# A change to a kernel

A Trainium2 kernel in Tile. Each change is traced through the code before it is run; then its result is given, and at the end why.

## The inputs

From the reference program:

~~~python
D_MODEL = 2048
BATCH = 1
SEQ = 512
DEPTH = 1
RW_HEADS = 16
RW_HEAD = 64
RW_DIM = RW_HEADS * RW_HEAD
DECAY_LORA = 96
ICLR_LORA = 96
GATE_LORA = 256
GN_EPS = 64e-5
ATT_HEADS = 16
ATT_KV_HEADS = 4
ATT_GROUP = ATT_HEADS // ATT_KV_HEADS
ATT_HEAD = 64
ATT_Q_DIM = ATT_HEADS * ATT_HEAD
ATT_KV_DIM = ATT_KV_HEADS * ATT_HEAD
WINDOW = 128
BLOCK = 128
D_FF = 5632
CONV_W = 3
RMS_EPS = 1e-6
NEG_BIG = -1e30
RW_SHIFT_COLS = 3 * RW_DIM + DECAY_LORA + ICLR_LORA + GATE_LORA
ATT_COLS = ATT_Q_DIM + 2 * ATT_KV_DIM
GATE_COLS = 2 * D_MODEL
IN_COLS = RW_SHIFT_COLS + ATT_COLS + GATE_COLS
kernel_name = "hybrid_rwkv7_swa_gated_convffn"
_drawn_inputs = setup_inputs
def setup_inputs(seed: int = 0) -> dict:
    key = jax.random.key(seed)
    ks = jax.random.split(key, 26)
    f32 = jnp.float32
    L = DEPTH
    nrm = lambda k, shape, s: jax.random.normal(k, shape, f32) * s
    return {
        "x": nrm(ks[0], (BATCH, SEQ, D_MODEL), 1.0),
        "norm1_g": 1.0 + nrm(ks[1], (L, D_MODEL), 0.02),
        "w_in": nrm(ks[2], (L, D_MODEL, IN_COLS), D_MODEL ** -0.5),
        "rw_mu": jax.random.uniform(ks[3], (L, RW_SHIFT_COLS), f32),
        "rw_w0": jax.random.uniform(ks[4], (L, RW_DIM), f32, -6.0, -1.0),
        "rw_w2": nrm(ks[5], (L, DECAY_LORA, RW_DIM), 0.1 * DECAY_LORA ** -0.5),
        "rw_a0": nrm(ks[6], (L, RW_DIM), 0.5),
        "rw_a2": nrm(ks[7], (L, ICLR_LORA, RW_DIM), ICLR_LORA ** -0.5),
        "rw_g2": nrm(ks[8], (L, GATE_LORA, RW_DIM), GATE_LORA ** -0.5),
        "rw_k_k": 0.85 + nrm(ks[9], (L, RW_DIM), 0.02),
        "rw_k_a": 1.0 + nrm(ks[10], (L, RW_DIM), 0.02),
        "rw_r_k": nrm(ks[11], (L, RW_HEADS, RW_HEAD), 0.1),
        "rw_gn_w": 1.0 + nrm(ks[12], (L, RW_DIM), 0.02),
        "rw_gn_b": nrm(ks[13], (L, RW_DIM), 0.02),
        "q_norm_g": 1.0 + nrm(ks[14], (L, ATT_HEAD), 0.02),
        "k_norm_g": 1.0 + nrm(ks[15], (L, ATT_HEAD), 0.02),
        "attn_sinks": nrm(ks[16], (L, ATT_HEADS), 0.5),
        "w_branch": nrm(ks[17], (L, RW_DIM + ATT_Q_DIM, D_MODEL), RW_DIM ** -0.5),
        "w_out": nrm(ks[18], (L, D_MODEL, D_MODEL), D_MODEL ** -0.5),
        "norm2_g": 1.0 + nrm(ks[19], (L, D_MODEL), 0.02),
        "w_up": nrm(ks[20], (L, D_MODEL, 2 * D_FF), D_MODEL ** -0.5),
        "conv_w": nrm(ks[21], (L, CONV_W, 2 * D_FF), CONV_W ** -0.5),
        "conv_b": nrm(ks[22], (L, 2 * D_FF), 0.02),
        "w_down": nrm(ks[23], (L, D_FF, D_MODEL), D_FF ** -0.5),
    }
def setup_inputs(seed=0):
    import zlib
    import numpy as np
    out = dict(_drawn_inputs(seed))
    spreads = {}
    factors = {'norm1_g': 4.031,
     'rw_w2': 64.0,
     'rw_k_k': 200.0,
     'rw_k_a': 8.0,
     'rw_gn_w': 200.0,
     'rw_gn_b': 200.0,
     'q_norm_g': 200.0,
     'k_norm_g': 200.0,
     'attn_sinks': 31.4,
     'norm2_g': 32.272,
     'conv_b': 32.296}
    for name, (base, spread) in spreads.items():
        noise = np.random.default_rng([zlib.crc32(name.encode()), seed]).standard_normal(out[name].shape)
        drawn = base * np.exp(spread * noise) if base else spread * noise
        out[name] = __import__('jax').numpy.asarray(drawn.astype(out[name].dtype))
    for name, factor in factors.items():
        out[name] = (out[name] * factor).astype(out[name].dtype)
    return out
~~~

## The kernel

This version passes the check below. Parts that the changes do not touch are left out, as marked.

~~~python
from contextlib import ExitStack
import concourse.bass as bass
import concourse.tile as tile
import numpy as np
from concourse import mybir
from concourse._compat import with_exitstack
F32 = mybir.dt.float32
F32R = mybir.dt.float32r
F16 = mybir.dt.float16
I32 = mybir.dt.int32
AF = mybir.ActivationFunctionType
ALU = mybir.AluOpType
AX = mybir.AxisListType
PSUM = bass.MemoryType.PSUM
DRAM = bass.MemoryType.DRAM
P = 128
S = 512
NT = S // P
HD = 64
C = 64
NCH = S // C
BLK = 128
WIN = 128
RMS_EPS = 1e-6
GN_EPS = 64e-5
SQE = float(np.exp(-0.5))
LEVELS = (1, 2, 4, 8, 16, 32)
SG = 4096.0
GATES_PER_PAIR = 3
# ... lines 30 to 54 left out
    def z_tiles(self):
        c = []
        for t in range(self.NKV):
            c += [self.c_ka + t * P, self.c_va + t * P]
        c += [self.c_q + t * P for t in range(self.NQ)]
        c += [self.c_wd, self.c_ad] + [self.c_gd + t * P for t in range(self.GL // P)]
        for p in range(self.NP):
            c += [getattr(self, "c_" + n) + p * P for n in "krv"]
        return c + [self.c_zr + t * P for t in range(2 * self.NK)]
CONST_PARTS = (
# ... lines 65 to 68 left out
CONST_AT = {}
# ... lines 70 to 73 left out
NCONST = _at
def shape_constants():
    out = np.zeros((P, NCONST), np.float32)
    def put(nm, a):
        o, n = CONST_AT[nm]
        out[:, o : o + n] = a
# ... lines 80 to 92 left out
    same = si // C == ti // C
# ... lines 94 to 101 left out
PROWS = {}
def param_rows(d):
    rows, at = {}, 0
    for nm, n in (
        ("mu", 3 * d.NP), ("a0", d.NP), ("k_k", d.NP), ("k_a", d.NP), ("r_k", d.NP), ("gn_w", d.NP),
        ("gn_b", d.NP), ("n1g", d.NK), ("n2g", d.NK), ("mugd", d.GL // P), ("muwd", 1), ("muad", 1),
        ("qg", 1), ("kg", 1),
    ):
        rows[nm] = at
        at += n
    assert at <= P
    return rows
@with_exitstack
def block_kernel(ctx: ExitStack, tc: tile.TileContext, d: Dims, a: dict, out: bass.AP):
    nc = tc.nc
    act, dve, pool, pe, sync = nc.scalar, nc.vector, nc.gpsimd, nc.tensor, nc.sync
    NK, NP, NQ, NKV, NF = d.NK, d.NP, d.NQ, d.NKV, d.NF
    const = ctx.enter_context(tc.tile_pool(name="const", bufs=1))
    dram = ctx.enter_context(tc.tile_pool(name="scratch", bufs=1, space=DRAM))
    o_rw_d = [dram.tile([P, S], F32, name=f"o_rw_d{p}") for p in range(NP)]
    o_at_d = dram.tile([d.QD, S], F32, name="o_at_d")
    gate_d = dram.tile([2 * d.D, S], F32, name="gate_d")
    x1_d = dram.tile([S, d.D], F32, name="x1_d")
    DH = d.D // 2
    NB = {"o": NK // 4, "dn": NF // 4}
    right_d = {w: [dram.tile([7, P, 2, S // 2], F32, name=f"h_{w}{j}") for j in range(n)] for w, n in NB.items()}
    sum_d = {w: {m: [dram.tile([2, P, DH], F32, name=f"{m}_{w}{j}") for j in range(n)] for m in ("s1", "s2", "s3", "s4")}
             for w, n in NB.items()}
    NPRE = 4
    up_d = {(f, n): dram.tile([P, DH], F32, name=f"{n}_u{f}") for f in range(NPRE) for n in ("s3", "s1", "P6", "P3")}
    ident = const.tile([P, P], F32, name="ident")
    sync.dma_start(ident, a["cst"][:, :P])
    ncv = 2 * NF
    par = const.tile([P, P + 4 * ncv], F32, name="par")
    abc = ExitStack()
    cstp = abc.enter_context(tc.tile_pool(name="cstp", bufs=1))
    cst = cstp.tile([P, NCONST - P], F32, name="cst")
    omu = cstp.tile([P, P], F32, name="omu")
    xd = a["x"]
    GF = 4
    BIG = max(NK * S, 4 * GF * S)
    big1 = abc.enter_context(tc.tile_pool(name="big1", bufs=1))
    wp = {"n": 0, "step": 3}
    for nm in ("raw", "hl"):
        wp[nm] = abc.enter_context(tc.tile_pool(name="w" + nm, bufs=4, reuse_waits="tile"))
    xin = ExitStack()
    p0 = xin.enter_context(tc.tile_pool(name="x0", bufs=1))
    xt = [p0.tile([P, d.D], F32, name=f"xi{t}") for t in range(NT)]
    for t in range(NT):
        sync.dma_start(xt[t], xd[t * P : (t + 1) * P])
    K = {nm: cst[:, o - P : o - P + n] for nm, (o, n) in CONST_AT.items() if o}
    PR = param_rows(d)
    pcol = par[:, :P]
    cw = par[:, P:].rearrange("p (j n) -> p j n", j=4)
    sinkb = cstp.tile([P, d.HQ], F32, name="sinkb")
    half = cstp.tile([P, 3, NP], F32, name="half")
    qgs = cstp.tile([P, 1], F32, name="qgs")
    def col(nm, i=0):
        return pcol[:, PR[nm] + i : PR[nm] + i + 1]
    def rsqrt_small(pl, ss, scale, eps, mx=None, tag="rq"):
        n = ss.shape[-1]
        tl = [pl.tile([P, 8], F32, name=f"{tag}{i}", tag=f"{tag}{i}", bufs=2)[:, :n] for i in range(3)]
        v, y, t = tl
        if mx is not None:
            dve.tensor_scalar(v, ss, mx, None, op0=ALU.max)
        else:
            dve.tensor_scalar(v, ss, scale, eps, op0=ALU.mult, op1=ALU.add)
        dve.tensor_scalar(t.bitcast(I32), v.bitcast(I32), 1, None, op0=ALU.logical_shift_right)
        dve.tensor_scalar(y.bitcast(I32), t.bitcast(I32), -1, 0x5F3759DF, op0=ALU.mult, op1=ALU.add)
        dve.tensor_scalar(v, v, -0.5, None, op0=ALU.mult)
        for _ in range(3):
            dve.tensor_tensor(t, y, y, op=ALU.mult)
            dve.tensor_tensor(t, t, v, op=ALU.mult)
            dve.scalar_tensor_tensor(y, t, 1.5, y, op0=ALU.add, op1=ALU.mult)
        return y
    pin = tc.keep_in_program_order
    def free(ins):
        return ins
    def split(hi, lo, src, pin=free):
        pin(act.activation(hi, src, AF.Copy))
        pin(dve.tensor_tensor(lo, src, hi.bitcast(F32) if hi.dtype == F32R else hi, op=ALU.subtract))
    def quarter(w, src, c):
        return sum_d[w][src][c] if isinstance(src, str) else a["w_" + w][src[0], src[1], 2 * c : 2 * c + 2]
    jobs, up_jobs = [], []
    for f in range(NPRE):
        w, t = a["w_up"][f], {n: up_d[f, n] for n in ("s3", "s1", "P6", "P3")}
        up_jobs += [(t["s3"], w[0, 0], w[1, 0]), (t["s1"], w[1, 0], w[1, 1]), (t["P6"], w[0, 0], t["s1"]),
                    (t["P3"], t["P6"], w[0, 1])]
    for w in ("o", "dn"):
        for kinds in (
# ... lines 192 to 194 left out
        ):
            jobs += [(sum_d[w][n][c][q], *(quarter(w, x, c)[q] for x in (first, second)))
                     for c in range(NB[w]) for q in range(2) for n, first, second in kinds]
    def sums_along():
        if not jobs:
            return lambda: None
        dst, first, second = jobs.pop(0)
        pin(sync.dma_start(dst, first, max_dma_last_dim=4096))
        return lambda: pool.dma_start(dst, second, accum_op=ALU.add, max_dma_last_dim=4096)
    def up_sum():
        if up_jobs:
            dst, *parts = up_jobs.pop(0)
            for i, src in enumerate(parts):
                pin(pool.dma_start(dst, src, accum_op=ALU.add if i else ALU.bypass, max_dma_last_dim=4096))
    def load_w(src):
        nk, ncol = src.shape[1:]
        n = nk * ncol
        raw = wp["raw"].tile([P, 512], F32, name="raw", tag="raw")[:, :n].rearrange("p (k c) -> p k c", c=ncol)
        wp["last"] = sync.dma_start(raw, src)
        hi = wp["hl"].tile([P, 512], F32R, name="whi", tag="whi")[:, :n].rearrange("p (k c) -> p k c", c=ncol)
        lo = wp["hl"].tile([P, 512], F32R, name="wlo", tag="wlo")[:, :n].rearrange("p (k c) -> p k c", c=ncol)
        act.activation(hi, raw, AF.Copy)
        dve.tensor_tensor(lo, raw, hi.bitcast(F32), op=ALU.subtract)
        wp["n"] += 1
        if wp["n"] % wp["step"] == 0:
            sums_along()()
        return hi, lo
    def project(acc, src, xhi, xlo, pre=()):
        nk = src.shape[1]
        for k0 in range(0, nk, 4):
            n = min(4, nk - k0)
            whi, wlo = pre[k0 // 4] if k0 // 4 < len(pre) else load_w(src[:, k0 : k0 + n])
            for j in range(n):
                k = k0 + j
                first, last = k == 0, k == nk - 1
                pe.matmul(acc, whi[:, j], xhi[:, k], start=first, stop=False)
                pe.matmul(acc, whi[:, j], xlo[:, k], start=False, stop=False)
                pe.matmul(acc, wlo[:, j], xhi[:, k], start=False, stop=last)
# ... lines 233 to 240 left out
    id16 = cstp.tile([P, P], F16, name="id16")
    def big(pl, nm, tag, dt=F32R):
        return pl.tile([P, BIG], dt, name=nm, tag=tag)
    def by_k(t, n=NK):
        return t[:, : n * S].rearrange("p (k s) -> p k s", s=S)
    pa = ExitStack()
    if True:
# ... lines 248 to 250 left out
        with tc.tile_pool(name="x0_ps", bufs=6, space=PSUM) as ps0:
            ssum = p0.tile([P, NT], F32, name="ssum")
            HT = NT // 2
            for h in range(2):
                for t in range(h * HT, (h + 1) * HT):
                    sq = p0.tile([P, d.D], F32, name="sqx", tag="sqx", bufs=1)
# ... lines 257 to 261 left out
            for h in range(2):
                hs = slice(h * HT * P, (h + 1) * HT * P)
                for k in range(NK):
                    ps = ps0.tile([P, HT * P], F32, name="ps_x", tag="x")
# ... lines 266 to 272 left out
        accp = pa.enter_context(tc.tile_pool(name="accA", bufs=3, space=PSUM, side="right", reuse_waits="tile"))
        def ztile(c0):
            acc = accp.tile([P, S], F32, name="acc", tag="acc")
            project(acc, zt[c0], xhi, xlo, first.pop(c0, ()))
            return acc
        gp = pa.enter_context(tc.tile_pool(name="gate", bufs=1, side="right"))
        gates = list(range(2 * NK))
        def emit_gate():
            if not gates:
                return
            i = gates.pop(0)
            acc = ztile(d.c_zr + i * P)
            g = gp.tile([P, S], F32, name="gt", tag="gt")
            act.activation(g, acc, AF.Tanh, scale=0.5)
            act.dma_start(gate_d[i * P : (i + 1) * P], g)
        def head_stats(ps, sq):
            dst = ps[:, 0 : 2 * NT].rearrange("p (h t) -> p t h", h=2)
            for t in range(NT):
                pe.matmul(dst[:, t], sq[:, t * P : (t + 1) * P], K["sel2"], start=True, stop=True)
        def head_rows(pl, ps, rs, tag="lg", bufs=1):
            pe.transpose(ps[0 : 2 * NT, 0:P], rs, ident)
            sm = pl.tile([2 * NT, P], F32, name="rsT", tag="rsT", bufs=2)
            dve.tensor_copy(sm, ps[0 : 2 * NT, 0:P])
            rd = dram.tile([2 * NT, P], F32, name="rsd", tag="rsd", bufs=4)
            sync.dma_start(rd, sm)
            rb = pl.tile([P, S], F32, name="rsb", tag=tag, bufs=bufs)
            src = rd.rearrange("(h t) c -> h (t c)", h=2)
            for h in range(2):
                sync.dma_start(rb[h * HD : (h + 1) * HD], src[h : h + 1].to_broadcast([HD, S]))
            return rb
        with ExitStack() as pt:
            ap_ = pt.enter_context(tc.tile_pool(name="att", bufs=1, reuse_waits="tile"))
            sps = pt.enter_context(tc.tile_pool(name="sc_ps", bufs=1, space=PSUM, reuse_waits="tile"))
            mps = pt.enter_context(tc.tile_pool(name="mi_ps", bufs=3, space=PSUM, reuse_waits="tile"))
            def small():
                return mps.tile([P, S], F32, name="mi", tag="mi")
            unscaled = []
            def finish():
                if unscaled:
                    dst, z, rb, then = unscaled.pop()
                    pin(dve.tensor_tensor(dst, z, rb, op=ALU.mult))
                    then()
            def qk_norm(acc, gain, dst, then=lambda: None):
                z = ap_.tile([P, S], F32, name="zq", tag="zq", bufs=3)
                dve.tensor_scalar(z, acc, gain, None, op0=ALU.mult)
                sq = ap_.tile([P, S], F32, name="sqq", tag="sqq", bufs=2)
                act.activation(sq, acc, AF.Square)
                ps = small()
                head_stats(ps, sq)
                rs = rsqrt_small(ap_, ps[:, 0 : 2 * NT], 1.0 / HD, RMS_EPS)
                rb = head_rows(ap_, small(), rs, bufs=2)
                finish()
                unscaled.append((dst, z, rb, then))
            NHK = d.KVD // HD
            kd = [ap_.tile([P, S], F32, name=f"kd{h}") for h in range(NHK)]
            vhl = ap_.tile([P, NT, NHK, 2, HD], F32R, name="vhl")
            for t in range(NKV):
                acc = ztile(d.c_ka + t * P)
                kn = ap_.tile([P, S], F32, name="kn", tag="kn", bufs=2)
                def copies(t=t, kn=kn):
                    for h in range(2):
                        for e in range(2):
                            act.dma_start(kd[2 * t + h][e * HD : (e + 1) * HD], kn[h * HD : (h + 1) * HD])
                qk_norm(acc, col("kg"), kn, copies)
                acc = ztile(d.c_va + t * P)
                vf = ap_.tile([P, S], F32, name="vf", tag="zq", bufs=3)
# ... lines 339 to 344 left out
            GQ = d.HQ // NHK
            def queries(g):
                qn = []
                for j in range(GQ // 2):
                    acc = ztile(d.c_q + (g * GQ // 2 + j) * P)
                    q = ap_.tile([P, S], F32, name=f"qn{j}", tag=f"qn{j}", bufs=2)
                    qk_norm(acc, qgs, q)
                    qn.append(q)
                return qn
            nxt = queries(0)
            for g in range(NHK):
# ... lines 356 to 361 left out
                oT = ap_.tile([P, GQ // 2, S], F32, name="oT", tag="oT", bufs=2)
                for n in range(NT):
# ... lines 364 to 366 left out
                    scp = [sps.tile([P, GQ // 2, 2 * BLK], F32, name=f"scp{e}", tag=f"scp{e}") for e in range(2)]
# ... lines 368 to 372 left out
                    sc = ap_.tile([P, GQ, 2 * BLK], F32, name="sc", tag="sc", bufs=2)
                    pr_ = ap_.tile([P, GQ, 2 * BLK], F32, name="pr", tag="pr", bufs=2)
# ... lines 375 to 378 left out
                    st = ap_.tile([P, 4, GQ], F32, name="st", tag="st", bufs=2)
# ... lines 380 to 392 left out
                    phl = [ap_.tile([P, 2, GQ, BLK], F32R, name=f"p{e}", tag=f"p{e}", bufs=2) for e in ("hi", "lo")]
# ... lines 394 to 405 left out
                    ol = ap_.tile([HD, S], F32, name="ol", tag="ol", bufs=2)
# ... lines 407 to 412 left out
        with ExitStack() as pr:
            lp = pr.enter_context(tc.tile_pool(name="lora", bufs=1, reuse_waits="tile"))
            zp_ = pr.enter_context(tc.tile_pool(name="zpad", bufs=1, reuse_waits="tile"))
            bd = pr.enter_context(tc.tile_pool(name="bd", bufs=1, reuse_waits="tile"))
            wk = pr.enter_context(tc.tile_pool(name="wk", bufs=1, reuse_waits="tile"))
            blk = pr.enter_context(tc.tile_pool(name="blk_ps", bufs=3, space=PSUM, reuse_waits="tile"))
            chn = pr.enter_context(tc.tile_pool(name="chn_ps", bufs=1, space=PSUM, reuse_waits="tile"))
            zpads = []
            for i in range(2):
                z = zp_.tile([P, S + 1], F32, name=f"zpad{i}")
                pool.memset(z[:, 0:1], 0.0)
                zpads.append(z)
            def shifted(acc, mucol, dst, i):
                z = zpads[i]
                act.activation(z[:, 1:], acc, AF.Identity, scale=pcol[:, mucol : mucol + 1])
                dve.scalar_tensor_tensor(dst, acc, omu[:, mucol : mucol + 1], z[:, 0:S], op0=ALU.mult, op1=ALU.add)
            def wtile(tag, bufs=1):
                return wk.tile([P, S], F32, name=tag, tag=tag, bufs=bufs)
            def bulk():
                return blk.tile([P, S], F32, name="bulk", tag="bulk")
            NG = d.GL // P
            thw = lp.tile([P, S], F32, name="thw")
            ads = lp.tile([P, 1 + NG, S], F32, name="ads")
# ... lines 436 to 442 left out
            adz = ads[:, 0]
            shifted(acc, PR["muad"], adz, 1)
            if d.AL < P:
                dve.memset(adz[d.AL : P], 0.0)
            for i in range(NG):
                acc = ztile(d.c_gd + i * P)
                t = wtile("lw")
                shifted(acc, PR["mugd"] + i, t, i % 2)
                act.activation(t, t, AF.Tanh, scale=0.5)
                dve.tensor_scalar(ads[:, 1 + i], t, 0.5, 0.5, op0=ALU.mult, op1=ALU.add)
            HV = ((0, C), (C, P))
            BAR = bd.tile([P, NCH, 2, 2, C], F32, name="BAR")
            BX, BKK = (bd.tile([P, NCH, P], F32, name=n) for n in ("BX", "BKK"))
            W2 = bd.tile([P, NCH, 4, C], F32, name="W2")
            AI = bd.tile([P, 2, NCH, P], F16, name="AI")
            BT = bd.tile([P, 2, NCH, P], F16, name="BT")
            AB, SV, UV = (bd.tile([P, NCH, 2, C], F32, name=n) for n in ("AB", "SV", "UV"))
            GY = bd.tile([P, NCH, 2, C], F32, name="GY")
            for h, (lo, hi) in enumerate(HV):
                ol, oh = HV[1 - h]
                pool.memset(BAR[ol:oh, :, h], 0.0)
                pool.memset(BX[lo:hi, :, ol:oh], 0.0)
                pool.memset(SV[lo:hi, 0, h], 0.0)
            Et = bd.tile([P, NCH, C + 1], F32, name="Et")
            pool.memset(Et[:, :, 0:1], 1.0)
            def r3(ap, c=C):
                return ap.rearrange("p (n c) -> p n c", c=c)
            def lora(ps, w, lo, hi):
                for i in range(lo, hi):
                    pe.matmul(ps, w[:, i], ads[:, i], start=i == lo, stop=i == hi - 1)
            def early(p):
                wl = lp.tile([P, 2 + NG, P], F32, name="wl", tag="wl", bufs=2)
                sync.dma_start(wl, a["lora"][p].rearrange("p (k c) -> p k c", c=P))
                w2, ag = wl[:, 0], wl[:, 1:]
                acc = ztile(d.c_k + p * P)
                kz = wtile("kz")
                shifted(acc, PR["mu"] + NP + p, kz, 0)
                kk = wtile("kk")
                dve.tensor_scalar(kk, kz, col("k_k", p), None, op0=ALU.mult)
                sq = wtile("lg")
                act.activation(sq, kk, AF.Square)
                ps = bulk()
                head_stats(ps, sq)
                rs = rsqrt_small(wk, ps[:, 0 : 2 * NT], None, None, mx=1e-24)
                rb = head_rows(wk, bulk(), rs, "lg")
                ps = bulk()
                for t in range(NT):
                    ts = slice(t * P, (t + 1) * P)
                    pe.matmul(ps[:, ts], thw[:, ts], w2, start=True, stop=True)
                lg = wtile("lw")
                act.activation(lg, ps, AF.Tanh, scale=0.5)
                dve.tensor_scalar(lg, lg, 1.0, None, op0=ALU.add)
                ps = bulk()
                for t in range(NT):
                    ts = slice(t * P, (t + 1) * P)
                    pe.matmul(ps[:, ts], lg[:, ts], K["tri"], start=True, stop=True)
                act.activation(Et[:, :, 1:], r3(ps), AF.Exp, scale=-0.5 * SQE)
                Ei = wtile("Ei")
                act.activation(Ei, ps, AF.Exp, scale=0.5 * SQE)
                ps = bulk()
                lora(ps, ag, 0, 1)
                ta = wtile("lw")
                act.activation(ta, ps, AF.Tanh, scale=0.5, bias=half[:, 0, p : p + 1])
                acc = ztile(d.c_r + p * P)
                rz = wtile("rz")
                shifted(acc, PR["mu"] + p, rz, 1)
                acc = ztile(d.c_v + p * P)
                vz = wtile("vz", 2)
                shifted(acc, PR["mu"] + 2 * NP + p, vz, 0)
                k2 = wtile("k2")
                dve.tensor_scalar(k2, ta, half[:, 1, p : p + 1], half[:, 2, p : p + 1], op0=ALU.mult, op1=ALU.add)
                dve.tensor_tensor(k2, k2, kz, op=ALU.mult)
                dve.tensor_scalar(ta, ta, 0.5, 0.5, op0=ALU.mult, op1=ALU.add)
                kb = kz
                pin(dve.tensor_tensor(kk, kk, rb, op=ALU.mult))
                dve.tensor_tensor(kb, kk, ta, op=ALU.mult)
                rk = wtile("lw")
                dve.scalar_tensor_tensor(rk, rz, col("r_k", p), k2, op0=ALU.mult, op1=ALU.mult)
                ps = bulk()
                pe.matmul(ps, K["bo"], rk, start=True, stop=True)
                bon = wtile("bon", 2)
                dve.tensor_tensor(bon, vz, ps, op=ALU.mult)
                return ag, Ei, kk, kb, k2, rz, vz, bon
            def late(p, st):
                ag, Ei, kk, kb, k2, rz, vz, bon = st
                Eex, Ein = Et[:, :, 0:C], Et[:, :, 1:]
                kb3, k23, Ei3, kk3, rz3 = (r3(x) for x in (kb, k2, Ei, kk, rz))
                for h, (lo, hi) in enumerate(HV):
                    ol, oh = HV[1 - h]
                    hs = slice(lo, hi)
# ... lines 533 to 536 left out
                ee = wk.tile([P, NCH], F32, name="ee", tag="ee")
                act.activation(ee, Et[:, :, C], AF.Copy)
                XIW = wk.tile([P, 4, NCH, C], F16, name="XIW", tag="rhl")
                X, IW = XIW[:, 0:2], XIW[:, 2].rearrange("p n (e c) -> p n e c", e=2)
                tt = wk.tile([P, NCH, C], F32, name="tt", tag="dd")
                HN = NCH // 2
                def mb(nm, n, h=None):
                    m = K[nm] if h is None else K[nm][h[0] : h[1]]
                    return m.unsqueeze(1).to_broadcast([m.shape[0], n, m.shape[-1]])
# ... lines 546 to 555 left out
                for g in range(2):
# ... lines 557 to 568 left out
                    at_ = wk.tile([P, HN, P], F32, name="at_", tag="at_")
# ... lines 570 to 593 left out
                HC = C // 2
                def mm3(ps, wt, both, hi):
                    for n in range(NCH):
                        pe.matmul(ps[:, n], wt[:, 0, n], both(n), start=True, stop=False)
                        pe.matmul(ps[:, n, 0], wt[:, 1, n], hi(n), start=False, stop=True)
                def halves(m, t):
                    return t.rearrange("p n (b w m) -> p n b w m", w=2, m=m)[:, :, :, 1]
                def level_sum():
                    return bulk().rearrange("p (n e c) -> p n e c", e=2, c=HC)
                def added(ps):
                    both = wk.tile([P, 2, NCH, HC], F32, name="tt", tag="dd")
                    tt, lo = both[:, 0], both[:, 1]
                    act.activation(lo, ps[:, :, 1], AF.Copy)
                    dve.tensor_tensor(tt, ps[:, :, 0], lo, op=ALU.add)
                    return tt
                for m in LEVELS[1:]:
# ... lines 610 to 631 left out
                    if not last:
                        act.activation(cols[0], tv, AF.Copy, scale=sc)
                        dve.scalar_tensor_tensor(cols[1], tv, sc, cols[0], op0=ALU.mult, op1=ALU.subtract)
                        ps = blk.tile([P, 2, NCH // 2, P], F16, name="bulk", tag="bulk")
# ... lines 636 to 644 left out
                for n in range(NCH):
                    ps = chn.tile([P, 2, C], F32, name="psG", tag="chn")
# ... lines 647 to 649 left out
                    ps = chn.tile([P, 2, C], F32, name="psU", tag="chn")
# ... lines 651 to 653 left out
                    if n % HN == 0:
                        s2 = chn.tile([P, HN, 2, C], F32, name="psS", tag="psS")
# ... lines 656 to 671 left out
                st = wk.tile([P, 2, NCH], F32, name="st", tag="st")
# ... lines 673 to 675 left out
                sq = wtile("gn")
# ... lines 677 to 681 left out
            def final(p, st):
                ag, bon, y = st
                ps = bulk().rearrange("p (t c) -> p t c", c=P)
                for t in range(NT):
                    pe.transpose(ps[:, t], y[:, t * P : (t + 1) * P], ident)
                yc = wtile("gn")
                dst = yc.rearrange("p (t w c) -> p t w c", w=2, c=C)
                for w, (rl, rh) in enumerate(HV):
                    for h, (lo, hi) in enumerate(HV):
                        ol, oh = HV[1 - h]
                        act.activation(dst[lo:hi, :, w], ps[rl:rh, :, ol:oh], AF.Copy)
                dve.tensor_scalar(yc, yc, col("gn_w", p), col("gn_b", p), op0=ALU.mult, op1=ALU.add)
                dve.tensor_tensor(yc, yc, bon, op=ALU.add)
                ps = bulk()
                lora(ps, ag, 1, 1 + NG)
                dve.tensor_tensor(yc, yc, ps, op=ALU.mult)
                pool.dma_start(o_rw_d[p], yc)
            st = early(0)
            for p in range(NP):
# ... lines 701 to 704 left out
                for _ in range(GATES_PER_PAIR * NK // 16):
                    emit_gate()
                    up_sum()
        xbs = ExitStack()
        xbp = xbs.enter_context(tc.tile_pool(name="xb", bufs=1, reuse_waits="tile"))
        tb = xbs.enter_context(tc.tile_pool(name="tb", bufs=4, reuse_waits="tile"))
        rhi, rlo = (xbp.tile([P, NP, S], F32R, name=f"r{e}") for e in ("hi", "lo"))
        with tc.tile_pool(name="ain", bufs=1, side="right", reuse_waits="tile") as ainp:
            ain = [ainp.tile([P, NQ // 2, S], F32, name=f"ain{i}") for i in range(2)]
            rin = [ainp.tile([P, S], F32, name=f"rin{i}") for i in range(NP)]
# ... lines 715 to 733 left out
    x1p = x1s.enter_context(tc.tile_pool(name="x1", bufs=1, side="right", reuse_waits="tile"))
    x1q = ExitStack()
    x1r = x1q.enter_context(tc.tile_pool(name="x1r", bufs=1, side="right", reuse_waits="tile"))
    xq = {(i, j): (x1r if (i, j) == (0, 1) else x1p).tile([P, NT // 2, DH], F32, name=f"x{i}{j}")
          for i in range(2) for j in range(2)}
    def x1(t, cs):
        i, j = cs.start // DH, t // (NT // 2)
        return xq[i, j][:, t % (NT // 2), cs.start - i * DH : cs.stop - i * DH]
    tcx = ExitStack()
    tcp = tcx.enter_context(tc.tile_pool(name="tcp", bufs=1, side="right", reuse_waits="tile"))
    KH = NK // 2
    TH = S // 2
    NQW = DH // S
    xyx = ExitStack()
    px = xyx.enter_context(tc.tile_pool(name="psX", bufs=1, space=PSUM, reuse_waits="tile"))
    RIGHT_AT = {"b11": 0, "b21": 1, "b22": 2, "t1": 3, "t3": 4, "t2": 5, "t4": 6}
    def factors(dst, even, odd, part, pin=free):
        h11, h12, h21, h22 = (x[:, j * TH : (j + 1) * TH] for x in (even, odd) for j in range(2))
        t1, t3, t2, t4 = (dst[:, i] for i in range(4))
        if part == 0:
            pin(dve.tensor_tensor(t1, h11, h12, op=ALU.subtract))
            pin(dve.tensor_tensor(t3, h22, h12, op=ALU.subtract))
        else:
            pin(dve.scalar_tensor_tensor(t2, t1, -1.0, h22, op0=ALU.mult, op1=ALU.subtract))
            pin(dve.scalar_tensor_tensor(t4, t2, -1.0, h21, op0=ALU.mult, op1=ALU.subtract))
    def store_factors(eng, w, pair, even, odd, tq, pin=free):
        c, q = divmod(pair, 2)
        dst = right_d[w][c]
        pin(eng.dma_start(dst[0, :, q], even[:, :TH]))
        pin(eng.dma_start(dst[1:3, :, q].rearrange("n p s -> p n s"), odd.rearrange("p (n s) -> p n s", s=TH)))
        pin(eng.dma_start(dst[3:7, :, q].rearrange("n p s -> p n s"), tq))
    hps = ExitStack()
    hp0 = hps.enter_context(tc.tile_pool(name="hhlC", bufs=2, side="right", reuse_waits="tile"))
    wp["step"] = 12
    with ExitStack() as pbb:
        accp = pbb.enter_context(tc.tile_pool(name="accB", bufs=4, space=PSUM, side="right", reuse_waits="tile"))
        mp = pbb.enter_context(tc.tile_pool(name="mt", bufs=2, side="right", reuse_waits="tile"))
        XC = NT * d.D // NK
        parts = ((rhi, rlo, 0, NP, 0), (ahi, alo, NP, NQ, 1))
# ... lines 773 to 775 left out
        for m, i in order:
            hi, lo, r0, n, gi = parts[i]
            second = m in g
            if not second:
                g[m] = tb.tile([P, 2, S], F32, name="gin", tag="gin")
# ... lines 781 to 786 left out
            acc = accp.tile([P, S], F32, name="acc", tag="acc")
# ... lines 788 to 796 left out
            if second:
                dve.tensor_tensor(g[m][:, 0], g[m][:, 0], g[m][:, 1], op=ALU.add)
                if m % 2:
                    mt = [g[m + e][:, 0] for e in (-1, 0)]
                    tq = mp.tile([P, 4, TH], F32, name="tq", tag="tq")
# ... lines 802 to 806 left out
    PRODUCTS = (
# ... lines 808 to 815 left out
    hlp = ctx.enter_context(tc.tile_pool(name="hlD", bufs=3, reuse_waits="tile"))
    rwp = ctx.enter_context(tc.tile_pool(name="rawD", bufs=6, reuse_waits="tile"))
    WC = KH * P
    def raw_tile(nm="raw", n=6):
        return rwp.tile([P, WC], F32, name=nm, tag=nm, bufs=n)
    def banks(pl, nm):
        return [[pl.tile([P, S], F32, name=f"{nm}{t}{q}") for q in range(NQW)] for t in range(NT // 2)]
    def fetch(w, i, c, pl, pin=free):
        hhi, hlo = (pl.tile([P, 2, TH], F32R, name=f"h{e}", tag=f"h{e}") for e in ("hi", "lo"))
        hr = pl.tile([P, 2, TH], F32, name="hraw", tag="hraw")
        pin(sync.dma_start(hr, right_d[w][c][RIGHT_AT[PRODUCTS[i][3]]]))
        return lambda: split(hhi, hlo, hr, pin), hhi, hlo
    def steps_of(w, i, acc, c, pl, got=None):
        _, start, src, _, _ = PRODUCTS[i]
# ... lines 830 to 832 left out
        for q in range(2):
            wr = raw_tile()
            sync.dma_start(wr, quarter(w, src, c)[q])
            whi, wlo = (hlp.tile([P, WC], F32R, name=f"w{e}", tag=f"w{e}") for e in ("hi", "lo"))
# ... lines 837 to 862 left out
    bqp = upx.enter_context(tc.tile_pool(name="bqA", bufs=1, reuse_waits="tile"))
    bq = {n: [bqp.tile([P, KH, TH], F32R, name=f"{n}{i}") for i in range(2)] for n in ("b11", "b21")}
    hp = hps.enter_context(tc.tile_pool(name="hhlO", bufs=3, reuse_waits="tile"))
    NCC = d.D // S
    ssp = tcp.tile([P, NT, NCC], F32, name="ssp")
    q11, q12, q21, q22 = (xq[i, j] for i in range(2) for j in range(2))
    tpx = ExitStack()
    def row_done(i, t, cc, cs):
        sq = sqp.tile([P, S], F32, name="sqc", tag="sqc", bufs=2)
        act.activation(sq, x1(t, cs), AF.Square, accum_out=ssp[:, t, cc : cc + 1])
        (act if i == 6 else pool).dma_start(x1_d[t * P : (t + 1) * P, cs], x1(t, cs))
    def norm_scale(h):
        ss = tcp.tile([P, NT // 2], F32, name=f"ss{h}")
        dve.reduce_sum(ss, ssp[:, 2 * h : 2 * h + 2], axis=AX.X)
        return rsqrt_small(tcp, ss, 1.0 / d.D, RMS_EPS)
    def normalise(h):
        r = norm_scale(h)
        for i in range(2):
            for t in range(NT // 2):
                part = xq[i, h][:, t]
                if t:
                    act.activation(part, part, AF.Copy, scale=r[:, t : t + 1])
                else:
                    dve.tensor_scalar(part, part, r[:, t : t + 1], None, op0=ALU.mult)
    def diagonals(h):
        r = norm_scale(h)
        dg = [tcp.tile([P, P], F32, name=f"dg{t}") for t in range(NT // 2)]
        for t in range(NT // 2):
            dve.tensor_scalar(dg[t], ident, r[:, t : t + 1], None, op0=ALU.mult)
        return dg
    def transposed(tps, i, q, dg=None):
        pss = []
        for k in range(KH):
            if k % 2 == 0:
                pss.append(tps.tile([P, 2, TH], F32, name="ps_t", tag="tp"))
# ... lines 898 to 911 left out
    def halves(t):
        return t.rearrange("p (a k) s -> p a (k s)", a=2)
    def high(n, q, pin=pin):
        pin(act.activation(halves(bq[n][0]), q, AF.Copy))
    def low(n, q, pin=pin):
        hi, lo = (halves(x) for x in bq[n])
        pin(dve.tensor_tensor(lo, q, hi.bitcast(F32), op=ALU.subtract))
    us = []
    dve.tensor_scalar(cw[:, 0:3, NF:], cw[:, 0:3, NF:], -1.0, None, op0=ALU.mult)
    class Block:
        def __init__(self, f):
            self.f, self.w, self.hl = f, {}, {}
            self.apart = 2 <= f < NPRE
        def load(self, n):
            f, w = self.f, self.w
            at = {"a11": (0, 0), "a12": (0, 1), "s3": (0, 0), "s1": (1, 0), "a22": (1, 1)}
            w[n] = raw_tile("a11", 2) if own(f, n) else raw_tile()
            sync.dma_start(w[n], up_d[f, n] if (f, n) in up_d else a["w_up"][(f, *at[n])])
            if n in ("s3", "s1") and f >= NPRE:
                pool.dma_start(w[n], a["w_up"][f, 1, int(n == "s1")], accum_op=ALU.add)
        def sums(self, n):
            w = self.w
            if n in ("P6", "P3") and self.f >= NPRE:
                t = w["a11"]
                pin(dve.tensor_tensor(t, t, w["s1" if n == "P6" else "a12"], op=ALU.add))
        def parts(self, n):
            t = self.w[{"P1": "a11", "P2": "a12", "P7": "s3", "P5": "s1", "Q4": "a22"}.get(n, n if self.f < NPRE else "a11")]
            hi, lo = (hlp.tile([P, WC], F32R, name=f"w{e}", tag=f"w{e}") for e in ("hi", "lo"))
            pin(act.activation(hi, t, AF.Copy))
            self.hl[n] = hi, lo
            return lambda: pin(dve.tensor_tensor(lo, t, hi.bitcast(F32), op=ALU.subtract))
        def mm(self, n):
            if n == "P1":
                x = ups.tile([P, S], F32, name="X", tag="X")
                self.X = x[:, :TH]
                self.Z = x[:, TH:] if self.f < NPRE else upy.tile([P, S], F32, name="Z", tag="Y")[:, :TH]
            if n == "P7":
                self.Y = upy.tile([P, S], F32, name="Y", tag="Y")[:, :TH]
# ... lines 950 to 959 left out
        def out(self, n):
            if n == "P7":
                return
            X, Y, Z = self.X, getattr(self, "Y", None), self.Z
            if n == "P1" and self.f < NPRE:
                self.t1 = up.tile([P, TH], F32, name="t1", tag="t1", bufs=NPRE)
# ... lines 966 to 988 left out
        def place(self):
            pin(act.activation(us[self.f % 2][:, 0, 2 : 2 + TH], self.t1, AF.Copy))
        def conv(self, part):
# ... lines 992 to 994 left out
            if part < 4:
# ... lines 996 to 998 left out
                if j == 0:
                    self.c = getattr(self, "c", {})
                    t = self.c[i] = upc.tile([P, S], F32, name=f"c{i}", tag=f"c{i}", bufs=3 - i)
# ... lines 1002 to 1010 left out
            else:
                if part == 5:
                    self.tq = upc.tile([P, 4, TH], F32, name="tq", tag="tq", bufs=2)
                factors(self.tq, B[f - 1].c[0], self.c[0], part - 5, pin)
        def keep(self):
            store_factors(act, "dn", self.f // 2, B[self.f - 1].c[0], self.c[0], self.tq, pin)
    B = [Block(f) for f in range(NF)]
    pre = range(NPRE)
    steps = [(f, n) for n in ("P1", "P2", "P7", "P6") for f in pre]
    steps += [(0, "P5"), (1, "P5"), (0, "Q4"), (0, "P3"), (1, "Q4"), (1, "P3")]
    steps += [(4, "P7"), (2, "P5"), (5, "P7"), (2, "Q4"), (3, "P5"), (2, "P3"), (3, "Q4"), (3, "P3")]
    steps += [(4, "P1"), (4, "P2"), (4, "P6"), (5, "P1"), (4, "P5"), (5, "P2"), (4, "Q4"), (4, "P3")]
    steps += [(5, "P6"), (6, "P7"), (5, "P5"), (6, "P1"), (5, "P3"), (5, "Q4")]
    steps += [(6, "P6"), (6, "P2"), (6, "P5"), (7, "P1"), (6, "Q4"), (6, "P3")]
    for f in range(7, NF):
        steps += [(f, n) for n in (("P7", "P6", "P2", "P5") if f + 1 < NF else ("P6", "P7", "P5", "P2"))]
        steps += [(f + 1, "P1")] if f + 1 < NF else []
        steps += [(f, "Q4"), (f, "P3")]
    queue, order = [], {x: i for i, x in enumerate(steps)}
    def own(f, n):
        return n in ("a11", "P6") and not 2 <= f < NPRE
    OF = {"P1": "a11", "P2": "a12", "P7": "s3", "P5": "s1", "Q4": "a22"}
    loads = []
    for at, (f, n) in enumerate(steps):
# ... lines 1035 to 1038 left out
    held = {True: [], False: []}
# ... lines 1040 to 1048 left out
    def issue_loads():
        while queue and (queue[0][2] is None or queue[0][2] in ready):
            f, n, _ = queue.pop(0)
            B[f].load(n)
    later = []
    def some_later(n):
        for _ in range(n):
            if later:
                later.pop(0)()
    def prep(i, n=1, split=False):
        if i < len(steps):
            f, nm = steps[i]
# ... lines 1061 to 1086 left out
    with tc.tile_pool(name="sqp", bufs=1, side="right", reuse_waits="tile") as sqp:
        yx = ExitStack()
        py = yx.enter_context(tc.tile_pool(name="psY", bufs=1, space=PSUM, side="right", reuse_waits="tile"))
        acc = {"X": banks(px, "X"), "Y": banks(py, "Y")}
        for i in range(len(PRODUCTS)):
            nm = PRODUCTS[i][0]
            last = i == len(PRODUCTS) - 1
            if last:
                yx.close()
                tps = tpx.enter_context(tc.tile_pool(name="tpD", bufs=4, space=PSUM, side="right", reuse_waits="tile"))
# ... lines 1097 to 1112 left out
    bqp = upx.enter_context(tc.tile_pool(name="bqB", bufs=1, reuse_waits="tile"))
    bq.update({n: [bqp.tile([P, KH, TH], F32R, name=f"{n}{i}") for i in range(2)] for n in ("b22", "t1", "t3", "t2", "t4")})
    up = upx.enter_context(tc.tile_pool(name="upw", bufs=1, side="left", reuse_waits="tile"))
    psx = ExitStack()
    ups = psx.enter_context(tc.tile_pool(name="upps", bufs=4, space=PSUM, reuse_waits="tile"))
# ... lines 1118 to 1128 left out
    pin(dve.tensor_tensor(q11, q11, q12, op=ALU.subtract))
# ... lines 1130 to 1133 left out
    pin(dve.tensor_tensor(q12, q22, q12, op=ALU.subtract))
# ... lines 1135 to 1145 left out
    upy = psx.enter_context(tc.tile_pool(name="uppy", bufs=4, space=PSUM, side="right", reuse_waits="tile"))
# ... lines 1147 to 1161 left out
    upu = upx.enter_context(tc.tile_pool(name="upu", bufs=1, side="left", reuse_waits="tile"))
    for i in range(2):
        u = upu.tile([P, 2, S + 2], F32, name=f"u{i}")
# ... lines 1165 to 1183 left out
    upc = upcx.enter_context(tc.tile_pool(name="upc", bufs=1, side="right", reuse_waits="tile"))
    hp0 = upcx.enter_context(tc.tile_pool(name="hhl0", bufs=1, side="right", reuse_waits="tile"))
# ... lines 1186 to 1195 left out
    def row_out(i, t, cc, cs):
        (sync if cc % 2 else act).dma_start(out[t * P : (t + 1) * P, cs], xa[:, t, cs])
    with ExitStack() as pd:
        pxy = pd.enter_context(tc.tile_pool(name="psD", bufs=1, space=PSUM, reuse_waits="tile"))
        acc = {n: banks(pxy, n) for n in "XY"}
        for i in range(len(PRODUCTS)):
            nm = PRODUCTS[i][0]
            for c in range(NB["dn"]):
                if i == 0 and c == 1:
# ... lines 1205 to 1209 left out
                    hp0 = pd.enter_context(tc.tile_pool(name="hhl", bufs=3, reuse_waits="tile"))
                    xp = pd.enter_context(tc.tile_pool(name="xacc", bufs=1, reuse_waits="tile"))
                    xa = xp.tile([P, NT, d.D], F32, name="xa")
# ... lines 1213 to 1216 left out
_INS = ["x", "w_in", "rw_w0", "rw_w2", "rw_a2", "rw_g2", "attn_sinks", "w_branch", "w_out", "w_up", "w_down"]
_ALL = _INS + [
# ... lines 1219 to 1226 left out
    def put(nm, x):
        x = np.asarray(x).reshape(-1)
        w = P if x.size % P == 0 else x.size
        rows[pr[nm] : pr[nm] + x.size // w, :w] = x.reshape(-1, w)
    mu, at = v["rw_mu"], 0
# ... lines 1232 to 1242 left out
    def tiles(w, cols):
        return np.stack([w[:, c : c + P].reshape(-1, P, P).transpose(1, 0, 2).reshape(P, -1) for c in cols])
    arrays["w_z"] = tiles(arrays.pop("w_in"), d.z_tiles())
    for nm, src in (("w_o", "w_out"), ("w_dn", "w_down")):
# ... lines 1247 to 1250 left out
    lora = np.zeros((d.NP, 2 + d.GL // P, P, P), np.float32)
    w2, w0, a2, g2 = (arrays.pop("rw_" + n) for n in ("w2", "w0", "a2", "g2"))
# ... lines 1253 to 1263 left out
def build(nc, arrays, d):
    aps = {
        k: nc.dram_tensor(f"in_{k}_dram", v.shape, mybir.dt.from_np(v.dtype), kind="ExternalInput").ap()
        for k, v in arrays.items()
    }
    out = nc.dram_tensor("out_0_dram", (S, d.D), F32, kind="ExternalOutput").ap()
    with tile.TileContext(nc) as tc:
        block_kernel(tc, d, aps, out)
def kernel(**inputs):
    import concourse.bacc as _bacc
    from concourse.bass_utils import run_bass_kernel_spmd as _run
    nc = _bacc.Bacc("TRN2", target_bir_lowering=False, num_devices=1)
    arrays, d = prepare(inputs)
    build(nc, arrays, d)
    r = _run(nc, [{f"in_{k}_dram": v for k, v in arrays.items()}], core_ids=[0])
    return r.results[0]["out_0_dram"].reshape(np.shape(inputs["x"]))
~~~

## The check

Each version is built for the chip and then run in the instruction-level simulator with its race detector on. The run must end, and the outputs must be finite and agree with the reference within bounds. A version can fail by a data race, a semaphore race, a deadlock, NaN or inf, wrong values, a read of memory that it has not written, or a refusal by the build. The simulator fills memory that was never written with NaN and refuses most reads of bytes that still belong to an earlier tile. Tile gives a tile its slot at its first write; tiles of one tag take their slots in the order in which the code first writes them, while other ready work may be reordered; a deadlock over slots is found when the kernel is built.

## Change 1, to the kernel above

~~~diff
--- before.py
+++ after.py
@@ -195,17 +195,12 @@
         ):
             jobs += [(sum_d[w][n][c][q], *(quarter(w, x, c)[q] for x in (first, second)))
                      for c in range(NB[w]) for q in range(2) for n, first, second in kinds]
-    def sums_along():
+    def sums_along(jobs=jobs):
         if not jobs:
             return lambda: None
         dst, first, second = jobs.pop(0)
         pin(sync.dma_start(dst, first, max_dma_last_dim=4096))
         return lambda: pool.dma_start(dst, second, accum_op=ALU.add, max_dma_last_dim=4096)
-    def up_sum():
-        if up_jobs:
-            dst, *parts = up_jobs.pop(0)
-            for i, src in enumerate(parts):
-                pin(pool.dma_start(dst, src, accum_op=ALU.add if i else ALU.bypass, max_dma_last_dim=4096))
     def load_w(src):
         nk, ncol = src.shape[1:]
         n = nk * ncol
@@ -432,7 +427,10 @@
                 return blk.tile([P, S], F32, name="bulk", tag="bulk")
             NG = d.GL // P
             thw = lp.tile([P, S], F32, name="thw")
-            ads = lp.tile([P, 1 + NG, S], F32, name="ads")
+            adz = lp.tile([P, S], F32, name="adz")
+            gdz = [lp.tile([P, NG, S], F32R, name=f"gd{e}") for e in ("hi", "lo")]
+            bor = lp.tile([P, P], F32R, name="bor")
+            dve.tensor_copy(bor, K["bo"])
             acc = ztile(d.c_wd)
             shifted(acc, PR["muwd"], thw, 0)
             act.activation(thw, thw, AF.Tanh)
@@ -440,7 +438,6 @@
                 dve.memset(thw[d.DL : P], 0.0)
             dve.memset(thw[d.DL : d.DL + 1], 1.0)
             acc = ztile(d.c_ad)
-            adz = ads[:, 0]
             shifted(acc, PR["muad"], adz, 1)
             if d.AL < P:
                 dve.memset(adz[d.AL : P], 0.0)
@@ -449,7 +446,8 @@
                 t = wtile("lw")
                 shifted(acc, PR["mugd"] + i, t, i % 2)
                 act.activation(t, t, AF.Tanh, scale=0.5)
-                dve.tensor_scalar(ads[:, 1 + i], t, 0.5, 0.5, op0=ALU.mult, op1=ALU.add)
+                dve.tensor_scalar(t, t, 0.5, 0.5, op0=ALU.mult, op1=ALU.add)
+                split(gdz[0][:, i], gdz[1][:, i], t)
             HV = ((0, C), (C, P))
             BAR = bd.tile([P, NCH, 2, 2, C], F32, name="BAR")
             BX, BKK = (bd.tile([P, NCH, P], F32, name=n) for n in ("BX", "BKK"))
@@ -467,13 +465,12 @@
             pool.memset(Et[:, :, 0:1], 1.0)
             def r3(ap, c=C):
                 return ap.rearrange("p (n c) -> p n c", c=c)
-            def lora(ps, w, lo, hi):
-                for i in range(lo, hi):
-                    pe.matmul(ps, w[:, i], ads[:, i], start=i == lo, stop=i == hi - 1)
             def early(p):
-                wl = lp.tile([P, 2 + NG, P], F32, name="wl", tag="wl", bufs=2)
+                wl = lp.tile([P, 2 + NG, P], F32, name="wl", tag="wl", bufs=1)
                 sync.dma_start(wl, a["lora"][p].rearrange("p (k c) -> p k c", c=P))
-                w2, ag = wl[:, 0], wl[:, 1:]
+                w2 = wl[:, 0]
+                ag = [lp.tile([P, NG, P], F32R, name=f"w{e}", tag=f"w{e}", bufs=2) for e in ("ghi", "glo")]
+                split(*ag, wl[:, 2:])
                 acc = ztile(d.c_k + p * P)
                 kz = wtile("kz")
                 shifted(acc, PR["mu"] + NP + p, kz, 0)
@@ -485,6 +482,7 @@
                 head_stats(ps, sq)
                 rs = rsqrt_small(wk, ps[:, 0 : 2 * NT], None, None, mx=1e-24)
                 rb = head_rows(wk, bulk(), rs, "lg")
+                sums_along(up_jobs)()
                 ps = bulk()
                 for t in range(NT):
                     ts = slice(t * P, (t + 1) * P)
@@ -500,12 +498,13 @@
                 Ei = wtile("Ei")
                 act.activation(Ei, ps, AF.Exp, scale=0.5 * SQE)
                 ps = bulk()
-                lora(ps, ag, 0, 1)
-                ta = wtile("lw")
+                pe.matmul(ps, wl[:, 1], adz, start=True, stop=True)
+                ta = wtile("at_")
                 act.activation(ta, ps, AF.Tanh, scale=0.5, bias=half[:, 0, p : p + 1])
                 acc = ztile(d.c_r + p * P)
                 rz = wtile("rz")
                 shifted(acc, PR["mu"] + p, rz, 1)
+                sums_along(up_jobs)()
                 acc = ztile(d.c_v + p * P)
                 vz = wtile("vz", 2)
                 shifted(acc, PR["mu"] + 2 * NP + p, vz, 0)
@@ -514,14 +513,17 @@
                 dve.tensor_tensor(k2, k2, kz, op=ALU.mult)
                 dve.tensor_scalar(ta, ta, 0.5, 0.5, op0=ALU.mult, op1=ALU.add)
                 kb = kz
+                rk = wtile("lw")
+                dve.scalar_tensor_tensor(rk, rz, col("r_k", p), k2, op0=ALU.mult, op1=ALU.mult)
+                rkl = [wk.tile([P, S], F32R, name=f"rk{e}", tag="gn" if e else "lg") for e in range(2)]
+                split(*rkl, rk)
+                ps = bulk()
+                for e in range(2):
+                    pe.matmul(ps, bor, rkl[e], start=e == 0, stop=e == 1)
+                bon = wtile("bon", 2)
+                dve.tensor_tensor(bon, vz, ps, op=ALU.mult)
                 pin(dve.tensor_tensor(kk, kk, rb, op=ALU.mult))
                 dve.tensor_tensor(kb, kk, ta, op=ALU.mult)
-                rk = wtile("lw")
-                dve.scalar_tensor_tensor(rk, rz, col("r_k", p), k2, op0=ALU.mult, op1=ALU.mult)
-                ps = bulk()
-                pe.matmul(ps, K["bo"], rk, start=True, stop=True)
-                bon = wtile("bon", 2)
-                dve.tensor_tensor(bon, vz, ps, op=ALU.mult)
                 return ag, Ei, kk, kb, k2, rz, vz, bon
             def late(p, st):
                 ag, Ei, kk, kb, k2, rz, vz, bon = st
@@ -693,7 +695,9 @@
                 dve.tensor_scalar(yc, yc, col("gn_w", p), col("gn_b", p), op0=ALU.mult, op1=ALU.add)
                 dve.tensor_tensor(yc, yc, bon, op=ALU.add)
                 ps = bulk()
-                lora(ps, ag, 1, 1 + NG)
+                for i in range(NG):
+                    for j, (l, r) in enumerate(((0, 0), (0, 1), (1, 0))):
+                        pe.matmul(ps, ag[l][:, i], gdz[r][:, i], start=i + j == 0, stop=i == NG - 1 and j == 2)
                 dve.tensor_tensor(yc, yc, ps, op=ALU.mult)
                 pool.dma_start(o_rw_d[p], yc)
             st = early(0)
@@ -704,7 +708,6 @@
                 final(p, lt)
                 for _ in range(GATES_PER_PAIR * NK // 16):
                     emit_gate()
-                    up_sum()
         xbs = ExitStack()
         xbp = xbs.enter_context(tc.tile_pool(name="xb", bufs=1, reuse_waits="tile"))
         tb = xbs.enter_context(tc.tile_pool(name="tb", bufs=4, reuse_waits="tile"))
@@ -1018,7 +1021,7 @@
     pre = range(NPRE)
     steps = [(f, n) for n in ("P1", "P2", "P7", "P6") for f in pre]
     steps += [(0, "P5"), (1, "P5"), (0, "Q4"), (0, "P3"), (1, "Q4"), (1, "P3")]
-    steps += [(4, "P7"), (2, "P5"), (5, "P7"), (2, "Q4"), (3, "P5"), (2, "P3"), (3, "Q4"), (3, "P3")]
+    steps += [(4, "P7"), (2, "P5"), (5, "P7"), (2, "Q4"), (3, "P5"), (2, "P3"), (3, "P3"), (3, "Q4")]
     steps += [(4, "P1"), (4, "P2"), (4, "P6"), (5, "P1"), (4, "P5"), (5, "P2"), (4, "Q4"), (4, "P3")]
     steps += [(5, "P6"), (6, "P7"), (5, "P5"), (6, "P1"), (5, "P3"), (5, "Q4")]
     steps += [(6, "P6"), (6, "P2"), (6, "P5"), (7, "P1"), (6, "Q4"), (6, "P3")]
~~~

### Trace

1. The diff, in order.
 - `sums_along(jobs=jobs)` gains a list argument and `up_sum` goes.
 - `ads` becomes `adz` (F32, [128,512]) plus `gdz` (two F32R, [128,2,512]). `bor` is an F32R copy of `K["bo"]`.
 - The gate loop finishes in `t`, then splits into `gdz`.
 - `lora` goes. `wl` drops to `bufs=1`; F32R tiles `wghi`/`wglo` with `bufs=2` carry the gate weights.
 - `early` gains two `sums_along(up_jobs)()` calls.
 - `ta` moves from tag "lw" to "at_".
 - `rk`, its split `rkl` (tags "lg", "gn"), the matmul pair and `bon` move ahead of `pin(dve.tensor_tensor(kk, kk, rb, op=ALU.mult))`.
 - `final` uses three products per `i`. The loop loses `up_sum()`.
 - `steps` swaps (3,"Q4") and (3,"P3").

2. Do all the up sums still get issued? `up_jobs` holds 4 per `f` for 4 values of `f`, so 16. Each `early` pops two, and NP = 1024/128 = 8. If the left-out lines 701 to 704 call `early` once per pair, 16 are popped. `up_jobs` is complete before the calls, and the default argument binds the list of sum jobs, also filled in place.

3. Are their DMAs ordered? For `P3`, `sync.dma_start(P3, P6)` reads what the pool accumulate of the previous job wrote. The Trainium skill's DMA page says that an accumulate next to another access needs the earlier completion semaphore. `up_d` entries are tiles of the `dram` pool, so their read-after-write and write-after-write edges are tracked across the sync and pool queues. The second DMA of each job is emitted right after the first. That closes the race.

4. Who writes the new operands? `adz` is written by `shifted(acc, PR["muad"], adz, 1)`, with `adz[d.AL : P]` cleared by the memset, and is read by `pe.matmul(ps, wl[:, 1], adz, ...)`, both operands F32. `gdz` is written for i = 0 and 1 by `split`. `ag` is written from `wl[:, 2:]`, [128,2,128], matching `[P, NG, P]`. `bor` is written by DVE before any `early`. Every F32R matmul pairs F32R with F32R, 512 columns in one bank.

5. Flags: `final` starts at i=0, j=0 and stops at i=1, j=2, giving six matmuls with one start and one stop. For i=1, j=0, `i + j` is 1, hence no restart. The bonus pair starts at e=0 and stops at e=1. The pairs (0,0), (0,1), (1,0) keep hi·hi, hi·lo and lo·hi, and the dropped lo·lo is tiny. `bor` looks like a block of ones; its constant lines are left out.

6. Can `wl` at one buffer stall? Its readers are the two `split` instructions, the `w2` matmuls and the `wl[:, 1]` matmul, all inside the same `early`. The next load follows all of them. The gate halves that live until `final` sit in `wghi`/`wglo`, two slots each.

7. Tag "at_": `ta` is [128,512] F32, 2048 bytes; `late`'s `at_` is [128,4,128], also 2048. `ta` dies at `kb`, before `late(p)`. Tag "lw" in `early` now runs `lg`, then `rk`; `lg` dies at the `K["tri"]` matmuls. Both turn over.

8. Tag "gn": `rkl[1]` dies at the second bonus matmul, and `yc` comes later. Whether `y` shares a tag is left out.

9. Tag "lg" in pool `wk`, one buffer. Its order in `early` is `sq = wtile("lg")`, then `rb = head_rows(wk, bulk(), rs, "lg")` with the default `bufs=1`, and now `rkl[0]` with `tag="gn" if e else "lg"`. Is `rb` dead when `rkl[0]` is first written? Its last reader is `pin(dve.tensor_tensor(kk, kk, rb, op=ALU.mult))`. In the diff that line now comes after the split, the matmuls and `bon`. So the ACT write of `rkl[0]` needs the slot that `rb` holds until the pinned multiply has read it.

10. Can the multiply go first? Its data (`kk`, `rb`) do not depend on `rkl`, so a free instruction could be moved up. It is, however, passed to `tc.keep_in_program_order`. Ahead of it on DVE in program order stand `lo = rk - hi`, which needs `rkl[0]`, and `bon = vz * ps`, which needs both matmuls on `rkl`. Kept in DVE order, the multiply waits for `bon`, `bon` for the matmul, the matmul for `rkl[0]`, `rkl[0]` for the slot, and the slot for the multiply. That closes a cycle in `early(0)`.

11. Does the pin order only pinned instructions among themselves? Between `rb` and the multiply the pinned ones are sync DMAs from `sums_along`, none needing `rkl`, so under that reading the multiply could move up and the cycle would open. No printed line defines the method. This multiply is the only pinned DVE instruction in `early`, which gives its pin little purpose unless it holds the place among ordinary DVE work. Before the change the multiply preceded the write of `rk`, and no later "lg" tile was written in `early`, so the pin was harmless.

12. Space: the `lora` pool was 6144 + 4096 = 10240 bytes per partition. It becomes 2048 + 8192 + 512 + 2048 + 4096 = 16896, so 6656 more. The total cannot be formed because tiles are left out.

13. The `steps` swap: for f=3 both entries have their own weights, `P3` through `up_d` and `Q4` through `a22`. `steps` already runs (5,"P3") before (5,"Q4"). The bodies of `mm` and `out` are partly left out, so nothing more follows.

14. Weighing: sums, dtypes, flags and the other tags hold as far as printed. The single "lg" slot, asked for by `rkl[0]` while `rb` still awaits a pinned DVE reader behind `rkl`'s own consumers, is the main fault and would be met at build in the first `early`. The forecast is a slot deadlock, with a pass remaining possible if pins order only one another.

Verdict before the run: it deadlocks (chance of passing: 39 in 100).

### Result

The version deadlocked.

~~~text
DeadlockException: Deadlock detected!
Tile wl_4875 (needed by I-4876, InstDMACopy from kernel.py::470) is waiting for a slot of tag 'wl' (without tag= or offset=, a tile's tag is its name) of pool 'lora' (bufs=1); all of that tag's slots are held by wl_3785.
Tile rk0_3258 (needed by I-3260, InstActivation from kernel.py::181) is waiting for a slot of tag 'lg' of pool 'wk' (bufs=1); all of that tag's slots are held by rsb_3069.
Tile kz_3868 (needed by I-3870, InstTensorScalarPtr from kernel.py::423) is waiting for a slot of tag 'kz' (without tag= or offset=, a tile's tag is its name) of pool 'wk' (bufs=1); all of that tag's slots are held by kz_3035.
Tile acc_5017 (needed by I-5024, InstMatmult from kernel.py::225) is waiting for a slot of tag 'acc' (without tag= or offset=, a tile's tag is its name) of pool 'accA' (bufs=3); all of that tag's slots are held by acc_3791, acc_4007, acc_4881.
Tile whi_5100 (needed by I-5102, InstActivation from kernel.py::211) is waiting for a slot of tag 'whi' (without tag= or offset=, a tile's tag is its name) of pool 'whl' (bufs=4); all of that tag's slots are held by whi_5020, whi_5038, whi_5056, whi_5076.
Tile raw_5214 (needed by I-5215, InstDMACopy from kernel.py::208) is waiting for a slot of tag 'raw' (without tag= or offset=, a tile's tag is its name) of pool 'wraw' (bufs=4); all of that tag's slots are held by raw_5098, raw_5116, raw_5136, raw_5154.
If the tiles on a line above must be live at the same time, raise bufs= for their tag or give some of them another tag.
  line 1280, in kernel: build(nc, arrays, d)
  line 1273, in build: with tile.TileContext(nc) as tc:
~~~

## Trying a fix

Steps 9 and 10 found it. `rk0_3258` waits for the single "lg" slot held by `rsb_3069`; the pinned multiply that frees it stands behind the `rkl` split and `bon`. A repair must put that multiply ahead of the split; doing so needs no extra buffer.

~~~diff
--- before.py
+++ after.py
@@ -516,4 +516,5 @@
                 rk = wtile("lw")
                 dve.scalar_tensor_tensor(rk, rz, col("r_k", p), k2, op0=ALU.mult, op1=ALU.mult)
+                pin(dve.tensor_tensor(kk, kk, rb, op=ALU.mult))
                 rkl = [wk.tile([P, S], F32R, name=f"rk{e}", tag="gn" if e else "lg") for e in range(2)]
                 split(*rkl, rk)
@@ -523,5 +524,4 @@
                 bon = wtile("bon", 2)
                 dve.tensor_tensor(bon, vz, ps, op=ALU.mult)
-                pin(dve.tensor_tensor(kk, kk, rb, op=ALU.mult))
                 dve.tensor_tensor(kb, kk, ta, op=ALU.mult)
                 return ag, Ei, kk, kb, k2, rz, vz, bon
~~~

The multiply now needs only `kk` and `rb`, and nothing ahead of it on DVE needs `rkl`. It reads `rb`, the "lg" slot turns over, and `rkl[0]` can be written. `kb` still follows `bon` and reads the scaled `kk`. The patch adds no space. Left over are tags "gn" and "at_" in left-out lines of `late`, and the swapped `steps`, none of which the first run reached a verdict on. Chance of passing: 80 in 100.

The patched version passed the check.

The run confirms that the earlier multiply removes the deadlock for the check; the patched version was not run on a chip. It cures the fault and gives up the multiply's place after `bon`. "A repair must put that multiply ahead of the split" is false: another tag or slot for `rkl[0]` would also break the cycle. The forecast places the uses of tags "gn" and "at_" in left-out lines of `late`, but `late` also has printed ones: `sq = wtile("gn")` and the tile `at_`.

## Why change 1 failed

In a tag with one slot, the next tile can be written only after the last reader of the tile before it, so that reader may not depend on anything that the new tile feeds. The rule comes from the slot order that the check states and from the order of the code. What holds the multiply in place is likely `keep_in_program_order`; the message does not name that edge. In the original kernel the multiply stood before `rk`, and `early` wrote no "lg" tile after `rb`.

On a chip. The build stops while the instructions are being ordered, so no program exists and nothing reaches a chip.

The trace in hindsight. The forecast was right. Steps 9 and 10 decided it. One figure is false, without weight for the verdict: step 12 gives 10240 and 16896 bytes as the whole `lora` pool but leaves out `thw`, 2048 bytes in both versions, so the printed tiles add up to 12288 and 18944. The growth of 6656 bytes holds, and so does the count of 16 up jobs against two pops in each of 8 `early` calls. Step 11's doubt is settled in effect: the multiply did not move ahead by itself, though the message does not say how the pin works. Steps 2, 8 and 13 rested on left-out lines; the patched version keeps their code and passed. Step 10's choice of `early(0)` is likely, since the message prints no pair index.

To carry over. When a new tile takes the tag of a `bufs=1` slot, find the last reader of the tile holding that slot, and check that it does not wait for anything that the new tile feeds, whether through data or through a kept order. A reader that stands after the new tile's consumers in the code is harmless if it is free to move ahead of them, and suspect if it is kept in program order.
